# A change to a kernel

A Trainium2 kernel in Tile. Each change is traced through the code before it is run; then its result is given, and at the end why.

## The inputs

From the reference program:

~~~python
D_MODEL = 1024
BATCH = 1
SEQ = 256
DEPTH = 2
N_MIXERS = 2
N_A_LAYERS = (DEPTH + 1) // 2
N_B_LAYERS = DEPTH // 2
HGRN_EXPAND = 128
HGRN_HEADS = D_MODEL // HGRN_EXPAND
HGRN_FDIM = HGRN_HEADS * HGRN_EXPAND
HGRN_IDIM = D_MODEL // HGRN_HEADS
HGRN_CHUNK = 64
ATTN_HEADS = 8
ATTN_HEAD_DIM = D_MODEL // ATTN_HEADS
MOBA_BLOCK = 256
MOBA_TOPK = 3
MOBA_QCHUNK = 32
REL_BUCKETS = 32
REL_MAX_DISTANCE = 1024
D_FF = -(-(8 * D_MODEL) // (3 * 256)) * 256
RMS_EPS = 1e-6
kernel_name = "hgrn2_moba_interleaved_hybrid"
_drawn_inputs = setup_inputs
def setup_inputs(seed: int = 0) -> dict:
    key = jax.random.key(seed)
    ks = jax.random.split(key, 14)
    nrm = lambda k, shape, fan_in: jax.random.normal(k, shape, jnp.float32) * (fan_in ** -0.5)
    gain = lambda k, shape: 1.0 + 0.02 * jax.random.normal(k, shape, jnp.float32)
    return {
        "x": jax.random.normal(ks[0], (BATCH, SEQ, D_MODEL), jnp.float32),
        "norm_mix": gain(ks[1], (DEPTH, D_MODEL)),
        "norm_ffn": gain(ks[2], (DEPTH, D_MODEL)),
        "hgrn_w_in": nrm(ks[3], (N_A_LAYERS, D_MODEL, 2 * HGRN_FDIM + 2 * D_MODEL), D_MODEL),
        "hgrn_lb_logits": 1.0 + 0.1 * jax.random.normal(ks[4], (N_A_LAYERS + 1, HGRN_FDIM), jnp.float32),
        "hgrn_out_norm": gain(ks[5], (N_A_LAYERS, D_MODEL)),
        "hgrn_w_out": nrm(ks[6], (N_A_LAYERS, D_MODEL, D_MODEL), D_MODEL),
        "moba_w_in": nrm(ks[7], (N_B_LAYERS, D_MODEL, 3 * D_MODEL), D_MODEL),
        "moba_w_out": nrm(ks[8], (N_B_LAYERS, D_MODEL, D_MODEL), D_MODEL),
        "rel_bias_table": 0.5 * jax.random.normal(ks[9], (REL_BUCKETS, ATTN_HEADS), jnp.float32),
        "ffn_w13": nrm(ks[10], (DEPTH, D_MODEL, 2 * D_FF), D_MODEL),
        "ffn_w2": nrm(ks[11], (DEPTH, D_FF, D_MODEL), D_FF),
        "final_norm": gain(ks[12], (D_MODEL,)),
    }
def setup_inputs(seed=0):
    import zlib
    import numpy as np
    out = dict(_drawn_inputs(seed))
    spreads = {}
    factors = {'norm_mix': 3.82,
     'norm_ffn': 2.915,
     'hgrn_lb_logits': 6.041,
     'hgrn_out_norm': 4.554,
     'final_norm': 2.883}
    for name, (base, spread) in spreads.items():
        noise = np.random.default_rng([zlib.crc32(name.encode()), seed]).standard_normal(out[name].shape)
        drawn = base * np.exp(spread * noise) if base else spread * noise
        out[name] = __import__('jax').numpy.asarray(drawn.astype(out[name].dtype))
    for name, factor in factors.items():
        out[name] = (out[name] * factor).astype(out[name].dtype)
    return out
~~~

## The kernel

This version passes the check below. Parts that the changes do not touch are left out, as marked.

~~~python
from contextlib import ExitStack
import concourse.bass as bass
import concourse.tile as tile
from concourse import mybir
from concourse._compat import with_exitstack
from concourse.masks import make_identity
FT = mybir.dt.float32
FR = mybir.dt.float32r
I32 = mybir.dt.int32
U8 = mybir.dt.uint8
AF = mybir.ActivationFunctionType
OP = mybir.AluOpType
P = 128
S = 256
D = 1024
DFF = 2816
NH = 8
KT = D // P
FTN = DFF // P
EPS = 1e-6
SCALE = float(P) ** -0.5
MASKED = -1.0e30
MAGIC = 0x5F3759DF
CHUNK = 1024
# ... lines 25 to 31 stand in the diff
def quad(layer, k):
    return [("ffn_w2", layer, k + a, 512 * b, 512) for a, b in ((0, 1), (1, 0), (1, 1), (0, 0))]
def weight_plan():
    plan = []
# ... lines 36 to 42 left out
    def column(name, layer, c0, ks=range(KT)):
        for k in ks:
            plan.append((name, layer, k, c0, P))
# ... lines 46 to 55 left out
    def ffn(layer):
# ... lines 57 to 68 left out
        last = [(k, nh) for k in range(FTN - 4, FTN) for nh in range(2)]
        for k, nh in last if layer else sorted(last, key=lambda p: p[::-1]):
            plan.append(("ffn_w2", layer, k, 512 * nh, 512))
    token_major("hgrn_w_in", 2 * D)
# ... lines 73 to 79 stand in the diff
    for h in range(NH):
        column("moba_w_in", 0, P * h)
        column("moba_w_in", 0, D + P * h)
    all_rows("moba_w_out")
# ... lines 84 to 88 left out
class Buf:
    def __init__(self, ring):
        self.ring, self.tile, self.readers, self.writers, self.held = ring, None, [], [], False
    def __getitem__(self, i):
        return self.tile[i]
class Ring:
    def __init__(self, make, bufs):
        self.make, self.bufs, self.past = make, bufs, []
    def new(self, held=False):
# ... lines 98 to 103 stand in the diff
    def new(self, held=False):
        b = Buf(self)
        b.held = held
        return b
    def first(self, order):
        best = None
        for s in self.slots:
            t = None if not s[2] else 0.0 if s[1] is None else order.done(s[1])
            if t is not None and (best is None or t < best[0]):
                best = t, s
        return best
# ... lines 115 to 119 left out
class Order:
# ... lines 121 to 123 left out
    def __init__(self):
        self.clock = {"V": 0.0, "A": 0.0, "G": 0.0, "S": 0.0}
        self.now = 0.0
        self.tile = 0.0
        self.dma = 0.0
        self.wait = {"V": [], "A": [], "G": [], "S": [], "T": []}
        self.seq = 0
    def op(self, eng, cost, fn, reads=(), writes=(), alloc=(), due=0.0, nbytes=0, early=None):
        o = Op()
        o.early = self.EARLY if early is None else early
        o.after, o.lag = None, 0.0
        o.eng, o.cost, o.fn, o.alloc, o.nbytes = eng, cost, fn, tuple(alloc), nbytes
        o.due, o.end, o.seq = self.tile + due, None, self.seq
        self.seq += 1
        deps = []
        for b in reads:
            deps += b.writers
        for b in writes:
            deps += b.readers
        o.deps = [d for d in dict.fromkeys(deps)]
        for b in reads:
            b.readers.append(o)
        for b in tuple(writes) + o.alloc:
            b.writers.append(o)
        self.wait[eng].append(o)
        return o
# ... lines 150 to 222 left out
    def need(self, cond):
        for _ in range(20000):
# ... lines 225 to 235 left out
        raise RuntimeError([(o.eng, o.due, o.fn) for w in self.wait.values() for o in w][:20])
# ... lines 237 to 251 left out
    def flush(self):
        while any(self.wait.values()):
            self.pump()
            self.now += 25.0
def cv(n, fast=False):
    return ((n / 2 if fast else n) + 66) / 0.96
def ca(n, ptr=0):
    return n / 1.2 + 93 + 93 * ptr
def cg(n):
    return 150 + 2.1 * n
def ct(n):
    return 4 * max(n, P) / 2.4 + 3
MM = 109.2
@with_exitstack
def hybrid_trunk(ctx: ExitStack, tc: tile.TileContext, wts, xT, par, gfin, tab, onehot, masks, out):
    nc = tc.nc
    V, A, G, T = nc.vector, nc.scalar, nc.gpsimd, nc.tensor
    ctx.enter_context(tc.manual_schedule())
    sb = ctx.enter_context(tc.tile_pool(name="sb", bufs=1))
    ps = ctx.enter_context(tc.tile_pool(name="ps", bufs=4, space=bass.MemoryType.PSUM))
    dr = ctx.enter_context(tc.tile_pool(name="dr", bufs=1, space=bass.MemoryType.DRAM))
    od = Order()
    rings = {}
    def cut(b, off, *dims):
        t = b.tile if hasattr(b, "ring") else b
        return bass.AP(tensor=t.tensor, offset=t.offset + off, ap=[list(t.ap[0])] + [list(d) for d in dims])
    def ring(tag, shape, bufs, dt=FT):
        if tag not in rings:
            rings[tag] = Ring(lambda: sb.tile(shape, dt, name=tag, tag=tag, bufs=bufs), bufs)
        return rings[tag]
    def new(tag, shape, bufs=1, dt=FT, held=False):
        return ring(tag, shape, bufs, dt).new(held)
    def alias(tag, other, shape, dt=FT):
        o = rings[other]
        rings[tag] = Ring(lambda: sb.tile(shape, dt, name=tag, tag=other, bufs=o.bufs), o.bufs)
        rings[tag].past = o.past
    def lay_out():
        sb.tile([P, 96], FT, name="lead")
        for t in ("whi", "wlo"):
            ring(t, [P, SUB], NSUB, FR).make()
        sb.tile([P, 48], FT, name="gap")
# ... lines 293 to 301 stand in the diff
        return b
    for g in "AB":
        rings["ps" + g] = Ring(lambda g=g: ps.tile([P, 512], FT, name="ps" + g, tag=g, bufs=4), 4)
# ... lines 305 to 313 left out
    class Mark:
        def __init__(self, end):
            self.end = end
    def wrote(b):
        b.writers = [Mark(od.now)]
    plan = weight_plan()
    RAW, NSUB = 6, 6
    lay_out()
    rings["raw"] = Slots([sb.tile([P, SUB], FT, name=f"raw{i}") for i in range(RAW)])
# ... lines 323 to 334 left out
    subs, at, then = [], 0, []
# ... lines 336 to 339 left out
    for si, (_, n) in enumerate(segs):
# ... lines 341 to 372 left out
                ws["A"] = od.op("V", cv(n, True), lambda h=h, r=src, n=n: V.tensor_copy(h[:, :n], r[:, :n]), reads=[src], alloc=[h],
                      due=due - 10)
# ... lines 375 to 377 left out
            ov = od.op("V", cv(n), lambda h=h, lo=lo, r=src, o=o, n=n: V.tensor_tensor(
                lo[:, :n], r[:, o:o + n], h[:, :n].bitcast(FT), op=OP.subtract), reads=[src, h], alloc=[lo], due=due + .01)
# ... lines 380 to 392 left out
    diffs, sums, splits = {}, {}, []
# ... lines 394 to 399 left out
        od.op("V", cv(512), lambda: V.tensor_tensor(d.tile, a[:, :512], a[:, 512:], op=OP.subtract), reads=[a], alloc=[d],
              due=due - 1)
# ... lines 402 to 404 left out
        od.op("V", cv(SUB), lambda: V.tensor_tensor(halves(t.tile), halves(a.tile), cut(b, 512, (-512, 2), (1, 512)),
                                                    op=OP.add), reads=[a, b], alloc=[t],
              due=due - 8 if quads[si] == FTN - 6 else due + 1)
        if quads[si] == FTN - 6:
            od.op("V", cv(SUB), lambda: V.tensor_tensor(b.tile, a.tile, b.tile, op=OP.add), reads=[a], writes=[b],
                  due=due - 7).deps.append(loads[si + 1])
            return
        c0 = segs[si][0]
        od.op("G", 1000, lambda: nc.gpsimd.dma_start(b.tile, wts[c0 // CHUNK], accum_op=OP.add), writes=[b],
              nbytes=2 * 524288, due=due + 1)
    class Piece:
        def __init__(self, i, c, n):
            self.i, self.c, self.n = i, c, n
# ... lines 418 to 447 left out
    def mm(o, a, b, start=False, stop=False):
        T.matmul(o, a, b, start=start, stop=stop, skip_group_check=True)
    class X:
        def __init__(self, tag, k, bufs=2):
            self.h = new(f"{tag}h{k}", [P, S], bufs, FR, held=True)
            self.l = new(f"{tag}l{k}", [P, S], bufs, FR, held=True)
# ... lines 454 to 461 left out
        def free(self):
            for b in (self.h, self.l):
                b.held = False
                b.readers.append(Mark(od.now))
    def mm_w(o, w, x, start=False, stop=False):
        mm(o, w.hi, x.hi, start=start)
# ... lines 468 to 470 left out
        mm(o, w.hi, x.lo, stop=stop)
        od.main(MM, 1)
        od.pump()
    def mm_x(o, x, w, tt, start=False, stop=False, cost=2 * MM, tiles=2.0):
# ... lines 475 to 488 left out
    ones = ones128[:, 0:1]
# ... lines 490 to 494 left out
    for _ in range(8):
# ... lines 496 to 498 left out
    od.now = 1000.0
    pv = fixed("pv", [P, 8, KT])
    class Issued:
        def __init__(self, si):
            self.si = si
# ... lines 504 to 507 left out
    od.op("S", 60, lambda: A.dma_start(pv.tile, par), writes=[pv], nbytes=32768, due=-100)
# ... lines 509 to 519 left out
    bt = new("bt", [P, NH * 3 * P])
    bt.tile = bt.ring.make()
    def inside(tag, c0, n, bufs, b=bt):
        turn = [0]
        def make():
            turn[0] += 1
            c = c0 + n * ((turn[0] - 1) % bufs)
# ... lines 527 to 537 stand in the diff
    oh = fixed("oh", [33, NOH])
    tb = fixed("tb", [33, NH])
    V.memset(tb[32:33, :], MASKED)
    for z in (od.op("S", 60, lambda: nc.sync.dma_start(oh.tile, onehot), writes=[oh], nbytes=60000, due=100),
              od.op("S", 60, lambda: nc.sync.dma_start(tb[:32, :], tab), writes=[tb], nbytes=4000, due=100)):
        z.deps.append(Issued(13))
    gain = lambda i: pv[:, i, :]
    def split_x(x, k, g, due):
        hi, lo, h = x[k].h, x[k].l, hb[k]
        od.op("A", ca(S, 1), lambda: A.activation(hi.tile, hT[:, k, :], AF.Copy, scale=gain(g)[:, k:k + 1]),
              reads=[h, pv], alloc=[hi], due=due)
        od.op("V", 396, lambda: V.scalar_tensor_tensor(lo.tile, hT[:, k, :], gain(g)[:, k:k + 1], hi.tile.bitcast(FT),
                                                       op0=OP.mult, op1=OP.subtract),
              reads=[h, pv, hi], alloc=[lo], due=due + .1)
    class Stats:
        def __init__(self):
            self.acc = None
        def add(self, fn, n, bs, due):
            if self.acc is None:
                self.acc = a = new("sqacc", [P, 512], 2)
                od.op("A", ca(n), lambda: A.activation(a[:, :n], fn(), AF.Square), reads=bs, alloc=[a], due=due)
            else:
                a = self.acc
                s = new("sq", [P, 512], 2)
# ... lines 562 to 591 stand in the diff
            c = bank(g)
            def spread():
                for tt in range(2):
                    T.transpose(c[:, tt * P:tt * P + P], y[:, tt:tt + 1].to_broadcast([P, P]), ident)
            od.op("T", 220, spread, reads=[y], alloc=[c], due=due, early=700.0)
            self.row = r = new("rrow", [P, S], 2)
            od.op("A", ca(S), lambda: A.activation(r.tile, c[:, :S], AF.Copy), reads=[c], alloc=[r], due=due - 40)
# ... lines 599 to 603 left out
            od.op("V", cv(512), lambda: V.tensor_tensor(t.tile, flat(), row.tile.unsqueeze(1).to_broadcast([P, 2, S]),
                                                        op=OP.mult), reads=[b, row], alloc=[t], due=due)
            od.op("V", cv(512), lambda: V.tensor_tensor(h2, t.tile, h2, op=OP.add), reads=[t], writes=hb[2 * i:2 * i + 2], due=due)
        else:
            od.op("V", cv(512), lambda: V.tensor_tensor(h2, flat(), h2, op=OP.add), reads=[b], writes=hb[2 * i:2 * i + 2], due=due)
# ... lines 609 to 624 left out
        for kk in ks:
# ... lines 626 to 653 left out
    def feature_major(name, layer, c0, x, g):
        b = main_bank(g)
        for k in range(KT):
            mm_w(b[:, :S], piece(name, layer, k, c0, P), x[k], start=(k == 0), stop=(k == KT - 1))
        wrote(b)
        b.held = False
        return b
    st0 = Stats()
    x0 = {k: X("x", k) for k in range(KT)}
    for k in range(KT):
        split_x(x0, k, 0, 8 * k - 5)
    for i in range(4):
# ... lines 666 to 672 stand in the diff
        od.op("V", 80, lambda i=i: V.tensor_tensor(le[:, i], gain(5 + i), lbm.tile, op=OP.subtract), reads=[lbm],
              writes=[le], due=50)
    od.op("A", 110, lambda: A.activation(le.tile, le.tile, AF.Exp), reads=[le], writes=[le], due=50)
    od.op("V", 80, lambda: V.tensor_tensor(lbm.tile, le[:, 0], le[:, 1], op=OP.add), reads=[le], writes=[lbm], due=60)
    od.op("V", 120, lambda: V.reciprocal(lbm.tile, lbm.tile), reads=[lbm], writes=[lbm], due=60)
# ... lines 678 to 683 stand in the diff
        hi, lo = xs[k].h, xs[k].l
        due = 72 + 1.5 * k
        od.op("V", 396, lambda: V.scalar_tensor_tensor(f.tile, hT[:, k, :], gain(0)[:, k:k + 1], st0.row.tile,
                                                       op0=OP.mult, op1=OP.mult), reads=[st0.row, hb[k]],
              alloc=[f], due=due)
        od.op("A", ca(S), lambda: A.activation(hi.tile, f.tile, AF.Copy), reads=[f], alloc=[hi], due=due)
        od.op("V", cv(S), lambda: V.tensor_tensor(lo.tile, f.tile, hi.tile.bitcast(FT), op=OP.subtract),
              reads=[f, hi], alloc=[lo], due=due)
    for k in range(KT):
        scaled_x(k)
    ii = new("ii", [P, 2, D])
    ii.tile = ii.ring.make()
    ii.ring.past.append(ii)
    def evac_i(nh, tt, b):
        od.op("A", ca(512, 1), lambda: A.activation(ii[:, tt, 512 * nh:512 * nh + 512], b[:, :], AF.Copy,
                                                    scale=st0.col[:, tt:tt + 1]),
# ... lines 700 to 705 left out
        od.op("G", 300, lambda t=t: G.memset(t.tile, 0.0), writes=[t], due=0)
    us = {}
    sto = Stats()
    def normed(h, b, due):
        if h:
            return b, lambda: b[:, :S]
        t = new("xsf", [P, S], 3)
# ... lines 713 to 724 stand in the diff
            b = bank("A", held=True)
            r = Ring(lambda: b.tile, 1)
            user = Buf(r)
            user.readers, user.writers = b.readers, b.writers
            r.past.append(user)
            scored[i] = b, r, user
            return b
        b, r, _ = scored[i]
# ... lines 733 to 757 stand in the diff
                  reads=[f], alloc=[k2], due=7)
            for m in (1, 2, 4, 8, 16, 32):
                a, t = self.tot[m], new(f"tot{2 * m}", [P, S // (2 * m)], 2)
                self.tot[2 * m] = t
                def prod(a=a, t=t):
                    v = a.tile.rearrange("p (b z) -> p b z", z=2)
                    G.tensor_tensor(t.tile, v[:, :, 0], v[:, :, 1], op=OP.mult)
                od.op("G", cg(S // (2 * m)), prod, reads=[a], alloc=[t], due=8)
# ... lines 766 to 900 stand in the diff
                  reads=[b3], writes=[pm], due=due)
            far = pm.writers[-1]
            def s0e():
                v = b0[:, :384].rearrange("p (a y x) -> p a y x", a=2, y=3)[:, :, 0:3:2]
# ... lines 905 to 910 left out
            self.pm = pm
            if before:
                before.result()
# ... lines 914 to 965 stand in the diff
    banks = [main_bank("B") for _ in range(4)]
    for k in range(KT):
        out_rows("hgrn_w_out", 0, k, us, banks, KT, lambda i: residual(i, banks[i], x1, 2, st1, sto.row, 4 * i))
# ... lines 969 to 977 left out
    od.op("A", ca(P), lambda: A.activation(heads(tbh.tile), many, AF.Copy), reads=[tb], alloc=[tbh], due=40)
    od.op("V", cv(P), lambda: V.tensor_tensor(heads(tbl.tile), many, heads(tbh.tile.bitcast(FT)), op=OP.subtract),
          reads=[tb, tbh], alloc=[tbl], due=40)
    od.op("A", ca(NOH), lambda: A.activation(ohr.tile, oh.tile, AF.Copy), reads=[oh], alloc=[ohr], due=40)
# ... lines 982 to 989 left out
    od.op("G", 1000, lambda: G.dma_start(scr, e.tile), reads=[e], writes=[scr_b], nbytes=4 * P * NOH, due=80)
# ... lines 991 to 997 left out
    at = [si for si, (c0, _) in enumerate(segs) if c0 >= c][0] + 26
    tables = [(r, 64, 1, rows(r, 1, 64)) for r in range(0, P, 64)]
    tables += [(r, REP, j, rows(off - r, NOH - 1, REP)) for r in range(0, P, REP) for j, off in ((0, 255), (2, 511))]
    for i, (r, n, j, src) in enumerate(tables):
# ... lines 1002 to 1032 left out
        for half in range(2):
# ... lines 1034 to 1043 left out
        def __init__(self, layer, x, stats, main, places, quadrants, turns, also=None):
# ... lines 1045 to 1049 left out
            od.op("V", 80, lambda: V.tensor_scalar(self.minus.tile, stats.col.tile, -1.0, None, op0=OP.mult),
                  reads=[stats.col], alloc=[self.minus], due=20)
# ... lines 1052 to 1086 left out
                od.op("A", ca(512), lambda b=b: A.activation(g.tile, b[:, :], AF.Copy), reads=[b], alloc=[g], due=0)
# ... lines 1088 to 1240 left out
    def evac_v(nh, tt, b):
# ... lines 1242 to 1251 left out
        od.op("A", ca(512, 1), lambda: A.activation(vv[:, tt, 512 * nh:512 * nh + 512], b[:, :], AF.Copy,
                                                    scale=st2.col[:, tt:tt + 1]), reads=[b, st2.col], writes=[vv], due=4)
    token_major("moba_w_in", 2 * D, x2, "A", evac_v, 1, (("hi", "hi"), ("hi", "lo"), ("lo", "hi")))
# ... lines 1255 to 1261 stand in the diff
        od.op("V", cv(S), lambda: V.tensor_tensor(k.tile, kb[:, :S], st2.row.tile, op=OP.mult), reads=[kb, st2.row],
              alloc=[k], due=4)
        od.op("A", ca(S), lambda: A.activation(kh.tile, k.tile, AF.Copy), reads=[k], alloc=[kh], due=5)
# ... lines 1265 to 1275 left out
        def scores():
            mm(b[:, P:384], qs[:, :P], kh.tile, start=True)
            mm(b[:, P:384], qs[:, P:], kh.tile)
            mm(b[:, P:384], qs[:, :P], kl.tile)
            mm(b[:, :P], q[:, :P], k[:, :P], stop=True)
# ... lines 1281 to 1305 left out
        def values():
            w = vsplit[h]
            mm(b3[:, :S], w[:, :P], ph.tile, start=True)
            mm(b3[:, :S], w[:, P:], ph.tile)
            mm(b3[:, :S], w[:, :P], pl.tile)
            mm(b3[:, P:S], vv[:, 1, hs], pt(slice(0, P)), stop=True)
# ... lines 1312 to 1349 left out
    FIN = ((1, 0, 256), (0, 0, 512), (1, 256, 256))
    class Final:
        def __init__(self, tt):
            self.tt = tt
            self.y = new("raw", [P, SUB], RAW)
            self.g = new("raw", [P, SUB], RAW)
            self.s = new("fs", [P, 3], 2)
# ... lines 1357 to 1464 left out
~~~

## The check

Each version is built for the chip and then run in the instruction-level simulator with its race detector on. The run must end, and the outputs must be finite and agree with the reference within bounds. A version can fail by a data race, a semaphore race, a deadlock, NaN or inf, wrong values, a read of memory that it has not written, or a refusal by the build. The simulator fills memory that was never written with NaN and refuses most reads of bytes that still belong to an earlier tile. Tile gives a tile its slot at its first write; tiles of one tag take their slots in the order in which the code first writes them, while other ready work may be reordered; a deadlock over slots is found when the kernel is built.

## Change 1, to the kernel above

~~~diff
--- before.py
+++ after.py
@@ -25,7 +25,6 @@
 SUB = 1024
 FIRST = (512, 512, 512, 512)
 LEVELS = (2, 4, 8, 16)
-JOINT = {4: 20, 8: 24, 16: 32, 32: 48, 64: 0}
 EVEN = slice(56, 56 + P)
 NOH = 640
 BUCKET_STARTS = tuple(range(17)) + (21, 27, 35, 46, 59, 77, 99, 128, 166, 216)
@@ -73,7 +72,9 @@
     for h in range(NH):
         column("hgrn_w_in", 0, D + P * h)
         column("hgrn_w_in", 0, P * h)
-        column("hgrn_w_in", 0, 3 * D + P * h)
+        if h:
+            column("hgrn_w_in", 0, 3 * D + P * h - P)
+    column("hgrn_w_in", 0, 4 * D - P)
     all_rows("hgrn_w_out")
     ffn(0)
     token_major("moba_w_in", 2 * D)
@@ -98,6 +99,14 @@
         b = Buf(self)
         b.held = held
         return b
+class Past(list):
+    def __init__(self, base):
+        self.base = base
+    def __len__(self):
+        return list.__len__(self) + len(self.base)
+    def __getitem__(self, i):
+        n = list.__len__(self)
+        return list.__getitem__(self, i) if -i <= n else self.base[i + n]
 class Slots:
     def __init__(self, tiles):
         self.slots = [[t, None, True] for t in tiles]
@@ -293,9 +302,11 @@
         for k in range(KT):
             for part in "hl":
                 ring(f"x{part}{k}", [P, S], 2, FR).make()
-        for m in (1, 2, 4, 8, 16, 32, 64):
+        for m in (1, 2):
             for part in "qk":
                 ring(f"{part}{m}", [P, S], 2).make()
+        for m in (4, 8, 16, 32, 64):
+            ring(f"kq{m}", [P, 512], 2).make()
     def fixed(tag, shape, dt=FT):
         b = new(tag, shape, 1, dt)
         b.tile = b.ring.make()
@@ -527,11 +538,14 @@
             return b.tile[:, c:c + n]
         rings[tag] = Ring(make, bufs)
         return c0 + n * bufs
-    at = inside("so", 0, S, 3)
-    at = inside("xsf", at, S, 3)
-    at = inside("q128", at + 24, P, 2)
-    at = inside("k128", at + 32, P, 2)
+    inside("so", 0, S, 6)
+    at = inside("xsf", 3 * S, S, 3)
+    at = inside("cross", at + 56, P, 2)
     pm_at = at + 40
+    at = pm_at + 6 * P
+    for m in (4, 8, 16, 32, 64):
+        at = inside(f"tot{m}", at, S // m, 2)
+    small_at = at
     mk = fixed("mk", [P, NMK], U8)
     o = od.op("S", 60, lambda: nc.sync.dma_start(mk.tile, masks), writes=[mk], nbytes=NMK * P, due=65)
     o.deps.append(Issued(11))
@@ -562,30 +576,31 @@
                 od.op("A", ca(n), lambda: A.activation(s[:, :n], fn(), AF.Square), reads=bs, alloc=[s], due=due)
                 od.op("V", cv(n), lambda: V.tensor_tensor(a[:, :n], a[:, :n], s[:, :n], op=OP.add),
                       reads=[s, a], writes=[a], due=due)
-        def add_half(self, i, fn, bs, due):
-            c = slice(i % 2 * S, i % 2 * S + S)
-            if i % 2 == 0:
-                self.part = new(*(("sqacc", [P, 512], 2) if self.acc is None else ("sq", [P, 512], 2)))
-            s = self.part
-            od.op("A", ca(S), lambda: A.activation(s[:, c], fn(), AF.Square), reads=bs if i % 2 == 0 else [*bs, s],
-                  due=due, **(dict(alloc=[s]) if i % 2 == 0 else dict(writes=[s])))
-            if i % 2 and self.acc is None:
-                self.acc = s
-            elif i % 2:
-                a = self.acc
-                od.op("V", cv(512), lambda: V.tensor_tensor(a.tile, a.tile, s.tile, op=OP.add), reads=[s, a], writes=[a],
-                      due=due)
         def finish(self, g, due, pow_cost=500):
             a = self.acc
             b = bank(g)
             od.op("V", cv(S), lambda: V.tensor_tensor(a[:, :S], a[:, :S], a[:, S:], op=OP.add), reads=[a], writes=[a],
                   due=due)
+            self.sums(a, b, due)
+            self.root(b, 0, g, due, pow_cost)
+        def sums(self, a, b, due):
             def sums():
                 for tt in range(2):
                     mm(b[:, tt:tt + 1], a[:, tt * P:tt * P + P], ones, start=(tt == 0), stop=True)
             od.op("T", 430, sums, reads=[a], alloc=[b], due=due, early=700.0)
+        def root(self, b, at, g, due, pow_cost=500):
             v = new("nv", [P, 2], 2)
-            od.op("V", 80, lambda: V.tensor_scalar(v.tile, b[:, :2], 1.0 / D, EPS, op0=OP.mult, op1=OP.add),
+            src = lambda: b[:, :2]
+            if at:
+                t, src = new("sq", [P, 512], 2), lambda: t[:, :2]
+                od.op("A", ca(2 * NH), lambda: A.activation(t[:, :2 * NH], b[:, at:at + 2 * NH], AF.Copy), reads=[b], alloc=[t],
+                      due=due - 40)
+                def total():
+                    for n in (NH, NH // 2, NH // 4):
+                        V.tensor_tensor(t[:, :n], t[:, :n], t[:, n:2 * n], op=OP.add)
+                od.op("V", 400, total, reads=[t], writes=[t], due=due - 40)
+                b = t
+            od.op("V", 80, lambda: V.tensor_scalar(v.tile, src(), 1.0 / D, EPS, op0=OP.mult, op1=OP.add),
                   reads=[b], alloc=[v], due=due - 40)
             self.col = y = new("ny", [P, 2], 4)
             od.op("G", pow_cost, lambda: G.tensor_tensor(y.tile, v.tile, mhalf, op=OP.pow), reads=[v], alloc=[y], due=due)
@@ -666,7 +681,11 @@
         st0.add(lambda i=i: hT[:, 2 * i:2 * i + 2, :].rearrange("p j t -> p (j t)"), 512,
                 [*hb[2 * i:2 * i + 2], x0[2 * i].h], 16 + 8 * i)
     st0.finish("A", 15)
-    lbm, le, lb, oml = (fixed(n, [P, KT]) if n != "le" else fixed(n, [P, 2, KT]) for n in ("lbm", "le", "lb", "oml"))
+    lbm, le, lb, oml = (Buf(None) for _ in range(4))
+    for i, t in enumerate((lbm, lb, oml)):
+        t.tile = bt.tile[:, small_at + KT * i:small_at + KT * i + KT]
+    le.tile = bt.tile[:, small_at + 3 * KT:small_at + 5 * KT].rearrange("p (i k) -> p i k", i=2)
+    assert small_at + 5 * KT <= NH * 3 * P, small_at
     od.op("V", 80, lambda: V.tensor_tensor(lbm.tile, gain(5), gain(6), op=OP.max),
           reads=[pv, x0[3].l], writes=[lbm], due=50)
     for i in range(2):
@@ -678,6 +697,9 @@
     od.op("V", 80, lambda: V.tensor_tensor(lb.tile, le[:, 0], lbm.tile, op=OP.mult), reads=[le, lbm], writes=[lb], due=60)
     od.op("V", 80, lambda: V.tensor_scalar(oml.tile, lb.tile, -1.0, 1.0, op0=OP.mult, op1=OP.add), reads=[lb],
           writes=[oml], due=60)
+    od.op("V", 80, lambda: V.tensor_scalar(oml.tile, oml.tile, 0.5, None, op0=OP.mult), reads=[oml], writes=[oml], due=60)
+    od.op("V", 80, lambda: V.tensor_tensor(lb.tile, lb.tile, oml.tile, op=OP.add), reads=[lb, oml], writes=[lb], due=60)
+    od.op("V", 80, lambda: V.tensor_scalar(pv[:, 4, :], pv[:, 4, :], 0.5, None, op0=OP.mult), reads=[pv], writes=[pv], due=60)
     xs = {k: X("x", k) for k in range(KT)}
     def scaled_x(k):
         f = new("xsf", [P, S], 3)
@@ -713,12 +735,15 @@
         od.op("V", cv(S), lambda: V.tensor_tensor(t.tile, b[:, :S], st0.row.tile, op=OP.mult), reads=[b, st0.row],
               alloc=[t], due=due)
         return t, lambda: t.tile
-    turn = [rings["k16"].make() for _ in range(2)]
-    def alternate():
-        turn.append(turn.pop(0))
-        return turn[1]
-    rings["k16"].make = alternate
-    zeroed = od.op("G", 1400, lambda: [G.memset(t, 0.0) for t in turn], due=0)
+    def two(ring, of=lambda t: t):
+        turn = [of(ring.make()) for _ in range(2)]
+        def alternate():
+            turn.append(turn.pop(0))
+            return turn[1]
+        ring.make = alternate
+        return turn
+    zeros = list(two(rings["q1"]))
+    zeroed = od.op("G", 1400, lambda: [G.memset(t, 0.0) for t in zeros], due=0)
     scored = {}
     def score_bank(h, i):
         if h == 0:
@@ -733,25 +758,26 @@
         u = r.new()
         scored[i] = b, r, u
         return u
+    def part(o, keys, moving, g, start=True, stop=True):
+        T.matmul(o, keys[:, 32 * g:32 * g + 32], moving, start=start, stop=stop, skip_group_check=True,
+                 tile_position=(0, 32 * g))
     class Core:
         def __init__(self, h, before):
             self.h, self.before = h, before
             self.f = new("ff", [P, S], 2)
-            self.so = new("so", [P, S], 3)
-            self.Q = {m: new(f"q{m}", [P, S], 2) for m in (4, 8, 16, 32, 64)}
-            self.even = new("q2", [P, S], 2)
-            self.k1 = new("k1", [P, S], 2)
-            self.K = {m: new(f"k{m}", [P, S], 2) for m in (2, 4, 8, 16, 32)}
-            self.K[64], self.kk = new("k128", [P, P], 2), new("k64", [P, S], 2)
+            self.so = new("so", [P, S], 6)
+            self.KQ = {m: new(f"kq{m}", [P, 512], 2) for m in (4, 8, 16, 32, 64)}
+            self.even, self.k1, self.k2 = new("q2", [P, S], 2), new("k1", [P, S], 2), new("k2", [P, S], 2)
+            self.kz, self.cross = new("q1", [P, S], 2), new("cross", [P, P], 2)
             self.tot = {1: self.f}
         def forget(self, b):
             h, f = self.h, self.f
             b, src = normed(h, b, 6)
             sg = new("sgf", [P, S], 2)
-            od.op("A", ca(S), lambda: A.activation(sg.tile, src(), AF.Sigmoid), reads=[b], alloc=[sg], due=6)
+            od.op("A", ca(S), lambda: A.activation(sg.tile, src(), AF.Tanh, scale=0.5), reads=[b], alloc=[sg], due=6)
             od.op("A", ca(S, 2), lambda: A.activation(f.tile, sg.tile, AF.Identity, scale=oml[:, h:h + 1],
                                                       bias=lb[:, h:h + 1]), reads=[sg, oml, lb], alloc=[f], due=6)
-            k1, k2 = self.k1, self.K[2]
+            k1, k2 = self.k1, self.k2
             od.op("A", ca(P), lambda: A.activation(k1[:, :P].rearrange("p (a t) -> p a t", a=2), first(f, 1), AF.Identity,
                                                    scale=-1.0, bias=1.0), reads=[f], alloc=[k1], due=7)
             od.op("A", ca(P), lambda: A.activation(second(k2, 1), second(f, 1), AF.Identity, scale=-1.0, bias=1.0),
@@ -766,135 +792,123 @@
         def query(self, b):
             f = self.f
             b, src = normed(self.h, b, 6)
-            sg = new("sgq", [P, S], 3)
-            self.mov = mov = new("mov", [P, 512], 2)
+            self.mov = mov = new("mov", [P, 512], 4)
             plain = lambda: mov[:, P:384].rearrange("p (a z t) -> p a z t", a=2, z=2)
             par = lambda t: t.rearrange("p (a t z) -> p a z t", a=2, z=2)
-            od.op("A", ca(S), lambda: A.activation(sg.tile, src(), AF.Sigmoid), reads=[b], alloc=[sg], due=6)
-            od.op("V", cv(S), lambda: V.tensor_tensor(plain(), par(src()), par(sg.tile), op=OP.mult),
-                  reads=[b, sg], alloc=[mov], due=6)
+            od.op("A", ca(S), lambda: A.activation(plain(), par(src()), AF.Silu), reads=[b], alloc=[mov], due=6)
             k1, ev = self.k1, self.even
             od.op("G", cg(P), lambda: G.tensor_tensor(
                 ev[:, EVEN].rearrange("p (a t) -> p a t", a=2), cut(mov, P, (192, 2), (1, 64)),
                 k1[:, :P].rearrange("p (a t) -> p a t", a=2), op=OP.mult), reads=[mov, k1], alloc=[ev], due=8)
             for n, m in enumerate((1, 2, 4, 8, 16, 32, 64)):
                 self.step(m, 9 + 3 * n)
-            self.scores(30)
         def gate(self, b):
             so = self.so
-            b, src = normed(self.h, b, 12)
-            od.op("A", ca(S), lambda: A.activation(so.tile, src(), AF.Sigmoid), reads=[b], alloc=[so], due=12)
+            od.op("A", ca(S), lambda: A.activation(so.tile, b[:, :S], AF.Tanh, scale=0.5), reads=[b], alloc=[so], due=12)
         def step(self, m, due):
-            Q, K, tot = self.Q, self.K, self.tot[m]
-            if m < 64:
-                k, kn = self.k1 if m == 1 else K[2], K[2]
-                n = P // m
-                bc = lambda z: cut(tot, z, (n + 1 - 2 * z, 2), (2, n // 2), (0, m))
-                if m == 1:
-                    q, pair = self.mov, self.tot[2]
-                    od.op("V", cv(P), lambda: V.tensor_tensor(
-                        cut(q, 0, (385, 2), (64, 2), (2, 32)), cut(q, P, (192, 2), (1, 2), (2, 32)),
-                        cut(tot, 0, (P + 1, 2), (2, 2), (4, 32)), op=OP.mult), reads=[q, tot], writes=[q], due=due)
-                    od.op("V", cv(P), lambda: V.tensor_tensor(
-                        cut(q, 1, (383, 2), (64, 2), (2, 32)), cut(q, 192, (64, 2), (1, 2), (2, 32)),
-                        cut(pair, 0, (64, 2), (1, 2), (2, 32)), op=OP.mult), reads=[q, pair], writes=[q], due=due)
-                    od.op("V", cv(P), lambda: V.tensor_tensor(
-                        first(kn, 1), k[:, :P].rearrange("p (a t) -> p a t", a=2), second(tot, 1), op=OP.mult),
-                        reads=[k, tot], writes=[kn], due=due).deps.append(kn.writers[0])
-                    return
-                elif m == 2:
-                    q, qn = self.mov, Q[4]
-                    of = lambda z: cut(q, 64 * z, (448 - P * z, 2), (2, 32), (1, 2))
-                else:
-                    q, qn = Q[m], Q[2 * m]
-                    of = lambda z: (first, second)[z](q, m)
-                od.op("V", cv(P), lambda: V.tensor_tensor(second(qn, m), of(1), bc(0), op=OP.mult), reads=[q, tot],
-                      alloc=[qn], due=due)
-                o = od.op("A", ca(P), lambda: A.activation(first(qn, m), of(0), AF.Copy), reads=[q], writes=[qn],
-                          due=due + .1)
-                o.deps.append(qn.writers[0])
-                kk, kn = self.kk, K[2 * m]
-                if m == 2:
-                    od.op("V", cv(P), lambda: V.tensor_tensor(first(kk, m), first(k, m), bc(1), op=OP.mult),
-                          reads=[k, tot], alloc=[kk], due=due)
-                    o = od.op("A", ca(P), lambda: A.activation(second(kk, m), second(k, m), AF.Copy), reads=[k],
-                              writes=[kk], due=due + .1)
-                    o.deps.append(kk.writers[0])
-                else:
-                    od.op("V", cv(P), lambda: V.tensor_tensor(first(kk, m), first(kk, m), bc(1), op=OP.mult),
-                          reads=[kk, tot], writes=[kk], due=due)
+            tot, k2 = self.tot[m], self.k2
+            n = P // m
+            if m == 1:
+                q, pair, k = self.mov, self.tot[2], self.k1
+                od.op("V", cv(P), lambda: V.tensor_tensor(
+                    cut(q, 0, (385, 2), (64, 2), (2, 32)), cut(q, P, (192, 2), (1, 2), (2, 32)),
+                    cut(tot, 0, (P + 1, 2), (2, 2), (4, 32)), op=OP.mult), reads=[q, tot], writes=[q], due=due)
+                od.op("V", cv(P), lambda: V.tensor_tensor(
+                    cut(q, 1, (383, 2), (64, 2), (2, 32)), cut(q, 192, (64, 2), (1, 2), (2, 32)),
+                    cut(pair, 0, (64, 2), (1, 2), (2, 32)), op=OP.mult), reads=[q, pair], writes=[q], due=due)
+                od.op("V", cv(P), lambda: V.tensor_tensor(
+                    first(k2, 1), k[:, :P].rearrange("p (a t) -> p a t", a=2), second(tot, 1), op=OP.mult),
+                    reads=[k, tot], writes=[k2], due=due).deps.append(k2.writers[0])
+            elif m == 2:
+                k, q, y, d = k2, self.mov, self.KQ[4], ((2 * m, 64 // m), (1, m))
+                o = od.op("V", cv(P), lambda: V.tensor_tensor(
+                    cut(y, 0, (384 + m, 2), *d), first(k, m), cut(tot, 1, (n - 1, 2), (2, n // 2), (0, m)), op=OP.mult),
+                    reads=[k, tot], alloc=[y], due=due)
+                od.op("V", cv(P), lambda: V.tensor_tensor(
+                    cut(y, S + m, (-P - m, 2), *d), cut(q, 64, (320, 2), (2, 32), (1, 2)),
+                    cut(tot, 0, (n + 1, 2), (2, n // 2), (0, m)), op=OP.mult), reads=[q, tot], writes=[y],
+                    due=due).after = o
+                od.op("A", ca(P), lambda: A.activation(cut(y, m, (384 - m, 2), *d), second(k, m), AF.Copy), reads=[k],
+                      writes=[y], due=due + .1).after = o
+                od.op("A", ca(P), lambda: A.activation(
+                    cut(y, S, (m - P, 2), *d), cut(q, 0, (448, 2), (2, 32), (1, 2)), AF.Copy), reads=[q], writes=[y],
+                    due=due + .1).after = o
+            elif m < 64:
+                x, y, d = self.KQ[m], self.KQ[2 * m], ((2 * m, P // m), (1, m))
+                o = od.op("V", cv(S), lambda: V.tensor_tensor(
+                    cut(y, 0, (S + m, 2), *d), cut(x, 0, (S + m, 2), *d), cut(tot, 1, (-1, 2), (2, n), (0, m)), op=OP.mult),
+                    reads=[x, tot], alloc=[y], due=due)
+                od.op("A", ca(S), lambda: A.activation(cut(y, m, (S - m, 2), *d), cut(x, m, (S - m, 2), *d), AF.Copy),
+                      reads=[x], writes=[y], due=due + .1).after = o
                 if m == 8:
-                    at = lambda t: cut(t, 0, (4 * m, 32 // m), (P + 2 * m, 2), (1, 2 * m))
-                    od.op("A", ca(P), lambda: A.activation(at(kn), at(kk), AF.Copy), reads=[kk], alloc=[kn],
-                          due=due + .2).deps.append(zeroed)
-                    return
-                od.op("A", ca(P), lambda: A.activation(
-                    joint(kn, 2 * m).rearrange("p (b z i) -> p b z i", z=2, i=2 * m),
-                    cut(kk, 0, (4 * m, 32 // m), (P + 2 * m, 2), (1, 2 * m)), AF.Copy), reads=[kk], alloc=[kn], due=due + .2)
-                return
-            self.q128 = q = new("q128", [P, P], 2)
-            Q, k = Q[64], self.kk
-            def last():
-                A.activation(q[:, :64], Q[:, P:192], AF.Copy, scale=tot[:, 3:4])
-                A.activation(q[:, 64:], Q[:, 192:], AF.Copy)
-                A.activation(k[:, :64], k[:, :64], AF.Copy, scale=tot[:, 1:2])
-            od.op("A", 3 * ca(64) + 186, last, reads=[Q, k, tot], writes=[k], alloc=[q], due=due)
+                    kz, e = self.kz, (1, 16)
+                    od.op("A", ca(P), lambda: A.activation(cut(kz, 0, (32, 4), (P + 16, 2), e), cut(y, 0, (32, 4), (400, 2), e),
+                                                           AF.Copy), reads=[y], alloc=[kz], due=due + .2).deps.append(zeroed)
+            else:
+                x, c = self.KQ[64], self.cross
+                od.op("V", cv(P), lambda: V.tensor_tensor(
+                    c.tile.rearrange("p (a t) -> p a t", a=2), cut(x, 0, (P, 2), (1, 64)), cut(tot, 1, (2, 2), (0, 64)),
+                    op=OP.mult), reads=[x, tot], alloc=[c], due=due)
         def scores(self, due):
-            h, Q, K, mov = self.h, self.Q, self.K, self.mov
+            h, KQ, k2, mov = self.h, self.KQ, self.k2, self.mov
             pm = pms[h % 2]
             moff = {2: 2 * P, 4: 3 * P, 8: 4 * P}
             def take(m, src):
                 d = ((2 * m, 64 // m), (1, m))
                 V.copy_predicated(cut(pm, m, (S - m, 2), *d), cut(mk, moff[m], (64, 2), (m, 64 // m), (1, m)), src)
-            def part(o, keys, moving, g, n):
-                T.matmul(o, keys[:, n * g:n * g + n], moving, start=True, stop=True, skip_group_check=True,
-                         tile_position=(0, n * g))
             def level(b, c, m):
-                keys = joint(K[m], m)
+                x = KQ[m]
                 for g in range(4):
-                    z, j, p = g % 2, g // 2, b[32 * g:32 * g + 32, :]
-                    if m == 32:
-                        at, to = m + 96 * z + 64 * j, 2 * P * z + 64 * j + m * (1 - z)
-                        part(p[:, to:to + m], keys, Q[m][:, at:at + m], g, m)
-                    elif m == 16:
+                    p, k = b[32 * g:32 * g + 32, :], 32 * g
+                    z, j = (g % 2, g // 2) if m == 32 else (g // 2, 0)
+                    if m == 16:
                         for z in range(2):
-                            at, to = m + 32 * g + (P - m) * z, 2 * P * z + 32 * g + m * (1 - z)
-                            part(p[:, to:to + m], K[m][:, P * z:P * z + P], Q[m][:, at:at + m], g, 32)
+                            at = 32 * g + m * (1 - z)
+                            part(p[:, 2 * P * z + at:2 * P * z + at + m], self.kz[:, P * z:P * z + P],
+                                 x[:, S - P * z + at:S - P * z + at + m], g)
+                    elif m > 16:
+                        at = 64 * j + m * (1 - z)
+                        part(p[:, 2 * P * z + at:2 * P * z + at + m], x[:, 384 * z:384 * z + P],
+                             x[:, S - P * z + at:S - P * z + at + m], g)
                     else:
-                        part(cut(p, c + 16 * g, (64, 2), (m, 16 // m), (1, m)), keys,
-                             cut(Q[m], m + 32 * g, (P - m, 2), (2 * m, 16 // m), (1, m)), g, 32)
+                        for z in range(2):
+                            part(cut(p, c + 64 * z + 16 * g, (m, 16 // m), (1, m)), x[:, 384 * z:384 * z + P],
+                                 cut(x, S - P * z + k + m * (1 - z), (2 * m, 16 // m), (1, m)), g)
             b0, b, b3 = (score_bank(h, i) for i in range(3))
-            ev, keys, before = self.even, K[64], self.before
+            self.sums, ev, before = b, self.even, self.before
+            earlier = before and before.before
             def products():
                 for a, (c, to) in enumerate(((64, 64), (S, 192))):
                     for g in range(4):
-                        part(cut(b0[32 * g:32 * g + 32, :], to + 16 * g, (64, 2), (1, 16)), K[2][:, a * P:a * P + P],
-                             cut(mov, c + 16 * g, (P, 2), (1, 16)), g, 32)
+                        part(cut(b0[32 * g:32 * g + 32, :], to + 16 * g, (64, 2), (1, 16)), k2[:, a * P:a * P + P],
+                             cut(mov, c + 16 * g, (P, 2), (1, 16)), g)
                 for g in range(4):
                     part(cut(b0[32 * g:32 * g + 32, :], 16 * g, (320, 2), (1, 16)), ones128,
-                         cut(ev, EVEN.start + 16 * g, (64, 2), (1, 16)), g, 32)
+                         cut(ev, EVEN.start + 16 * g, (64, 2), (1, 16)), g)
                 for i, m in enumerate((4, 8)):
                     level(b, P * i, m)
-                for m in (16, 32):
+                for m in (16, 32, 64):
                     level(b3, 0, m)
-                for z in range(2):
-                    to = 2 * P * z + 64 * (1 - z)
-                    part(b3[64 * z:64 * z + 64, to:to + 64], keys, Q[64][:, 64 + 64 * z:P + 64 * z], z, 64)
-                mm(b3[:, P:2 * P], self.kk[:, :P], self.q128.tile, start=True, stop=True)
+                for g in range(4):
+                    keys = self.cross if g < 2 else KQ[64]
+                    part(b3[32 * g:32 * g + 32, P:192], keys, self.cross[:, 64:], g)
+                    part(b3[32 * g:32 * g + 32, 192:S], keys, KQ[64][:, 192:S], g)
+                if earlier:
+                    earlier.squares(b)
                 if before:
                     before.values()
-            reads = [ev, mov, self.kk, self.q128, *K.values(), *Q.values()]
+            reads = [ev, mov, k2, self.kz, self.cross, *KQ.values()]
             kw = dict(reads=reads, alloc=[b0, b, b3]) if h else dict(reads=reads, writes=[b0, b, b3])
             if before:
                 before.b4 = score_bank(h - 1, 3)
-                kw["reads"] += [ii, before.pm]
+                kw["reads"] += [ii, before.pm] + ([earlier.sq] if earlier else [])
                 kw["alloc"].append(before.b4)
             if h == 0:
                 for t in (b0, b, b3):
                     od.op("A", ca(384), lambda t=t: A.activation(t[:, :3 * P], pm.tile.rearrange("p a t -> p (a t)"), AF.Copy),
                           reads=[pm], alloc=[t], due=due - 25)
-            o = od.op("T", 1600, products, due=due, early=2800.0, **kw)
-            o.lag = 1200.0
+            o = od.op("T", 1600, products, due=due, early=2800.0 if h < 4 else 1500.0, **kw)
+            o.lag = 1200.0 if h < 4 else 600.0
             if h == 0:
                 o.deps += b0.writers[:1] + b.writers[:1] + b3.writers[:1]
             od.op("A", ca(3 * P), lambda: A.activation(pm.tile.rearrange("p a t -> p (a t)"), b3[:, :3 * P], AF.Copy),
@@ -914,52 +928,86 @@
         def values(self):
             pm, b4 = self.pm, self.b4
             hs = slice(self.h * P, self.h * P + P)
-            mm(b4[:, :S], ii[:, 0, hs], pm[:, 0:2, :].rearrange("p a t -> p (a t)"), start=True)
-            mm(b4[:, P:S], ii[:, 1, hs], pm[:, 2, :], stop=True)
+            for g in range(4):
+                part(b4[32 * g:32 * g + 32, :S], ii[:, 0, hs], pm[:, 0:2, :].rearrange("p a t -> p (a t)"), g, stop=False)
+            for g in range(4):
+                part(b4[32 * g:32 * g + 32, P:S], ii[:, 1, hs], pm[:, 2, :], g, start=False)
+        def squares(self, b):
+            for tt in range(2):
+                for g in range(4):
+                    c = 384 + 2 * self.h + tt
+                    part(b[32 * g:32 * g + 32, c:c + 1], self.sq[:, P * tt:P * tt + P], ones, g)
         def finish(self):
-            self.b4 = score_bank(self.h, 3)
-            od.op("T", ct(S) + ct(P), self.values, reads=[ii, self.pm], alloc=[self.b4], due=0)
+            self.b4, b, last = score_bank(self.h, 3), self.sums, self.before
+            def values():
+                self.values()
+                last.squares(b)
+            od.op("T", 700, values, reads=[ii, self.pm, last.sq], writes=[b], alloc=[self.b4], due=0,
+                  early=700.0)
             self.result()
+            od.op("T", 300, lambda: self.squares(b), reads=[self.sq], writes=[b], due=0)
         def result(self):
             h, so, b4 = self.h, self.so, self.b4
-            due = 30
+            due = 14
             us[h] = X("x", h)
             hi, lo = us[h].h, us[h].l
             u = new("u", [P, S], 3)
-            od.op("V", 396, lambda: V.scalar_tensor_tensor(u.tile, b4[:, :S], gain(4)[:, h:h + 1], so.tile, op0=OP.mult,
-                                                           op1=OP.mult), reads=[b4, so], alloc=[u], due=due)
-            sto.add_half(h, lambda: b4[:, :S], [b4], due)
-            od.op("A", ca(S), lambda: A.activation(hi.tile, u.tile, AF.Copy), reads=[u], alloc=[hi], due=due)
-            od.op("V", cv(S), lambda: V.tensor_tensor(lo.tile, u.tile, hi.tile.bitcast(FT), op=OP.subtract),
-                  reads=[u, hi], alloc=[lo], due=due)
+            od.op("V", 396, lambda: V.scalar_tensor_tensor(u.tile, so.tile, 1.0, b4[:, :S], op0=OP.add, op1=OP.mult), reads=[b4, so], alloc=[u], due=due)
+            self.sq = sq = new("sq", [P, 512], 2)
+            od.op("A", ca(S), lambda: A.activation(sq[:, :S], b4[:, :S], AF.Square), reads=[b4], alloc=[sq], due=due)
+            g = gain(4)[:, h:h + 1]
+            od.op("A", ca(S, 1), lambda: A.activation(hi.tile, u.tile, AF.Copy, scale=g), reads=[u, pv], alloc=[hi], due=due)
+            od.op("V", cv(S), lambda: V.scalar_tensor_tensor(lo.tile, u.tile, g, hi.tile.bitcast(FT), op0=OP.mult,
+                                                             op1=OP.subtract), reads=[u, hi], alloc=[lo], due=due)
     for i, (tag, n, pad) in enumerate((("sgf", S, 16), ("ff", S, 48), ("mov", 512, 56))):
         sb.tile([P, pad], FT, name=f"gap{i}")
         ring(tag, [P, n], 2).make()
+    r, turn = rings["mov"], []
+    r.bufs = 4
+    def four(make=r.make):
+        turn.append(len(turn) % 4)
+        return make() if turn[-1] < 2 else sb.tile([P, 512], FT, name="yt", tag="yt", bufs=2)
+    r.make = four
     first = lambda b, m: cut(b, 0, (P + m, 2), (2 * m, 64 // m), *[(1, m)][:m - 1])
-    joint = lambda b, m: b[:, JOINT[m]:JOINT[m] + P]
     second = lambda b, m: cut(b, m, (P - m, 2), (2 * m, 64 // m), *[(1, m)][:m - 1])
     c = None
     for h in range(NH):
-        c = Core(h, c)
+        last, c = c, Core(h, c)
         xx = xs if h else x0
         c.forget(feature_major("hgrn_w_in", 0, D + P * h, xx, "B"))
         c.query(feature_major("hgrn_w_in", 0, P * h, xx, "B"))
-        c.gate(feature_major("hgrn_w_in", 0, 3 * D + P * h, xx, "B"))
+        if last:
+            last.gate(feature_major("hgrn_w_in", 0, 3 * D + P * (h - 1), xs, "B"))
+        c.scores(22 if h else 30)
         if h == 0:
             for k in range(KT):
                 x0[k].free()
+    c.gate(feature_major("hgrn_w_in", 0, 3 * D + P * (NH - 1), xs, "B"))
     c.finish()
+    for k in range(KT):
+        xs[k].free()
+    sto.root(c.sums, 384, "A", 40)
     for b, _, u in scored.values():
         b.readers += u.readers + u.writers
         b.held = False
-    for k in range(KT):
-        xs[k].free()
-    sto.finish("A", 40)
+    rings["mov"].bufs = 2
     ring("yt", [P, 2, S], 2)
     for n, m in enumerate((1, 2, 4, 8, 16, 32, 64)):
-        alias(f"hh{n}", f"q{m}", [P, S], FR)
-        alias(f"hl{n}", f"k{m}", [P, S], FR)
+        if m < 4:
+            alias(f"hh{n}", f"q{m}", [P, S], FR)
+            alias(f"hl{n}", f"k{m}", [P, S], FR)
+            continue
+        pair = []
+        def half(i, pair=pair, m=m, turn=None):
+            if not pair:
+                pair += [sb.tile([P, 512], FR, name=f"kq{m}", tag=f"kq{m}", bufs=2) for _ in range(2)]
+            turn.append(turn.pop(0))
+            return pair[turn[0]][:, S * i:S * i + S]
+        for i, hl in enumerate("hl"):
+            rings[f"h{hl}{n}"] = r = Ring(lambda i=i, half=half, turn=[0, 1]: half(i, turn=turn), 2)
+            r.past = Past(rings[f"kq{m}"].past)
     alias("lg", "mov", [P, 512])
+    alias("kf", "ff", [P, S])
     alias("pt", "sq", [P, 512])
     x1 = {k: X("x", k) for k in range(KT)}
     st1 = Stats()
@@ -1255,7 +1303,7 @@
     ao = {}
     def attend(h, qb, kb):
         hs = slice(h * P, h * P + P)
-        q, k = new("sgf", [P, S], 2), new("ff", [P, S], 2)
+        q, k = new("sgf", [P, S], 2), new("kf", [P, S], 2)
         kh, kl, qs, ph, pl = (rings[f"hl{i}"].new() for i in range(1, 6))
         od.op("V", 396, lambda: V.scalar_tensor_tensor(q.tile, qb[:, :S], SCALE, st2.row.tile, op0=OP.mult, op1=OP.mult),
               reads=[qb, st2.row], alloc=[q], due=2)
~~~

### Trace

1. The hunks in diff order.
- `JOINT` is dropped.
- `weight_plan`: the gate column moves one head later.
- `Past`: a list that falls back on a base list.
- `lay_out`: q4..q64 and k4..k64 become `kq4`..`kq64`, [P, 512], 2 slots each.
- `bt` is re-cut: `so` 6 slots, `xsf`, `cross`, `tot4`..`tot64`, small constants.
- `Stats`: `add_half` goes; `sums` and `root` are split out of `finish`.
- `oml`, `lb` and `pv[:, 4]` are rescaled for Tanh.
- `two` and `zeros` act on ring `q1`.
- `Core`: new steps, `part` products, `squares`, `result`.
- `mov` gets 4 slots, two of them under tag `yt`; then `hh`/`hl` rings over `kq`, and alias `kf`.

2. Does the weight order match its consumer? The plan gives f0, q0, f1, q1, gate0, ..., f7, q7, gate6, then `4 * D - P`. The loop calls `forget(h)`, `query(h)`, `last.gate` at `3 * D + P * (h - 1)`, and ends at 3D + 896 = 4D − 128. They are equal. Every gate uses `xs`, which already carries the row scale, so `b[:, :S]` without `normed` is right for head 0 too.

3. Tanh arithmetic. sigmoid(x) = 0.5 + 0.5 tanh(x/2). `oml` is halved, then `lb + oml` is stored, so f = (oml/2)·tanh + lb + oml/2. The `lb` addition reads the halved `oml` through its writers. The output is (tanh + 1)·b4·(g/2), with `pv[:, 4, :]` halved; `hi` lists `pv` among its reads, and `lo` follows `hi`. Silu replaces x·sigmoid(x). All of it agrees.

4. `bt` in columns. `so` takes 0..1535, `xsf` 768..1535, `cross` 1592..1847, pm 1888..2655. The tot slots take 2·(64+32+16+8+4) = 248, up to 2903; small constants 2904..2943. The limit is 3072, so the assert holds.
Do `so` slots 3 to 5 clobber `xsf`? `xsf` serves `scaled_x` (8 uses) and head 0's two `normed` calls. Slot 3 is first written by gate 3, after head 4's f and q matmuls. Those need `xs`, hence all the `scaled_x` work, and head 0's Tanh and Silu stand heads earlier in due order. The overlap is dead by then.

5. Layout of `kq`. Step m = 2: K offsets 0 and 384+2 (first blocks), 2 and 384 (second); Q offsets 256+2 and 128, 256 and 130. So K0 is at 0, Q1 at 128, Q0 at 256, K1 at 384. The four APs fill all 512 columns.
Step m = 4, n = 32: `cut(y, 0, (260, 2), (8, 32), (1, 4))` covers even blocks of 0..255 and odd blocks of 256..511. The factor `cut(tot, 1, (-1, 2), (2, 32), (0, 4))` is the odd totals for the first and the even ones for the second. K0 even by tile 0 odd, Q1 even by tile 1 odd, Q0 odd by tile 0 even, K1 odd by tile 1 even: the same pairing as the removed `bc(0)` and `bc(1)`. The ACT copy at 4 and 256 is the exact complement. Step 32 has n = 4, likewise.

6. Are the products the removed ones?
- m = 16, g = 1, z = 0: kz[:, 32:64], Q at 256+48, output 48..63. z = 1: Q at 128+32, output 256+32.
- m = 32, g = 3: z = 1, j = 1, keys 384+96, Q 128+64, output 256+64; the old `to` gives 256+64.
- m = 64: g = 0, 1 give output 64..127; g = 2, 3 give 256..319. Same as before.
- Cross: `cross` holds K0[0:64]·tot[1] and Q1[0:64]·tot[3]; keys 64..127 come from `KQ[64]` unchanged. Four quadrants times two column halves fill b3[:, 128:256].
- m = 4, 8: rows outside the level's pairs hold finite products, as the joint keys gave, and the masked copy selects.
`part` uses column tiles only (row position 0); the Trainium skill's PSUM page allows different column tiles to write one bank at once.

7. `kz` unwritten columns: `zeros` memsets both `q1` tiles, and the copy writes only 16 columns of each 32, with `.deps.append(zeroed)`. Copy source 400 = 384+16, K1 odd blocks; destination 144 = 128+16. Closed.

8. `values` by quadrants: four matmuls with start over columns 0..255, then four without over 128..255. The Trainium skill's PSUM page says a starting matmul clears the bits of its bank and written quadrants only, so quadrant g's bits stay set for its second matmul. The sum is right.

9. `squares` in the bank of levels 4 and 8: column 384 + 2h + tt, 16 columns, while levels use 0..255 and head 0's seed 0..383. Every write there has start and nothing accumulates, so clearing bits leaves the data.
Is every column written before `root` copies 384..399? Products of h = 2..7 write cores 0..5, `finish` writes core 6 beside `values`, the last op core 7. `r = Ring(lambda: b.tile, 1)` keeps one tile across heads. The folding 8, 4, 2 sums the heads and leaves tt in columns 0 and 1.
`sq` has two slots: sq(h−1) takes the slot of sq(h−3), whose reader `products` of h−1 was queued earlier. `root` takes core 6's slot, read by `values`. No cycle.

10. `root` asks for `bank("A")` while the four A banks are held. Does it deadlock? `od.op` only appends to `self.wait`; no pump stands between `sto.root` and `b.held = False`. The release loop then adds `u.readers`, which now include the copy of 384..399, so the order chosen is the needed one.

11. `so` before `result`: `last.gate` precedes `c.scores`, which calls `before.result()`; head 7's gate precedes `finish`. The `us` tiles take x0's slots, freed after head 0.

12. `mov` over `yt`: turns 0, 1 are mov and 2, 3 yt, repeating; bytes equal, 2048 each. `bufs = 2` is restored before `alias("lg", "mov")`. Then for the next tile of tag `mov` past[-2] is head 6, later than heads 4 and 5, which hold that tag's slots. The residual's `yt` comes after the output projection, which needs head 7's result. Closed.

13. `Past`: at n = 0, index −2 gives base[-2], head 6; at n = 1, base[-1], head 7. `half` returns `pair[1]` first, then `pair[0]`; the first written takes the slot released by head 6. Each of hh and hl owns its `turn`, and halves do not overlap. The users of `past` and `.after` in `Order` are left out, so nothing is concluded from them.

14. Space: ten k/q rings of 2 × 1 KiB become five of 2 × 2 KiB, equal. The tot rings and constants shrink; `yt` already existed. Operands: V's `u` has one PSUM input, Pool touches only SBUF, negative steps lie in later dims only.

15. No fault is met. The riskiest new access is the read of columns 384..399 of a bank that later starts keep clearing; it closes on the single tile per ring and on starts that clear bits, not data. Left-out users of removed names remain the uncertainty. The forecast is a pass.

Verdict before the run: it passes the check (chance of passing: 76 in 100).

### Result

The version read memory that it had not written, or went out of bounds.

~~~text
RuntimeError: Attempt to read data for sbuf tensor sq_2342 (id: 288) accessed memory that's potentially conflicting with
  - sq_257 (line 289, id: 54)
~~~

## Trying a fix

The read was made through `sq_2342`, a late `sq` tile, and touched bytes still owned by `sq_257`, an earlier tile of that tag; line 289 and id 54 belong to `sq_257`, id 288 to `sq_2342`. In `root`, the copy's lambda reads `b[:, at:at + 2 * NH]`, but `od.op` only queues it. The added line `b = t` then rebinds `b`, so when the lambda runs, `b` is `t`. With `at` 384 it reads columns 384 to 399 of the `sq` tile, of which it writes only 0 to 15. The operation's `reads=[b]` was evaluated earlier and still names the bank. A repair can fix the lambda's source to the bank when it is created. Binding it there leaves the later `tensor_scalar` dependency on `t` intact.

~~~diff
--- before.py
+++ after.py
@@ -594,5 +594,5 @@
             if at:
                 t, src = new("sq", [P, 512], 2), lambda: t[:, :2]
-                od.op("A", ca(2 * NH), lambda: A.activation(t[:, :2 * NH], b[:, at:at + 2 * NH], AF.Copy), reads=[b], alloc=[t],
+                od.op("A", ca(2 * NH), lambda b=b: A.activation(t[:, :2 * NH], b[:, at:at + 2 * NH], AF.Copy), reads=[b], alloc=[t],
                       due=due - 40)
                 def total():
~~~

The default argument keeps the PSUM bank, so the copy reads the 16 columns that `squares` wrote for eight heads, and the three additions leave the two token columns. No tile, wait or byte is added. The other new lambdas in `root`, `result` and `finish` capture names that are not rebound. What remains open lies after this read: the `Past` rings, `half` tiles and `kf`, which rest partly on left-out lines and may hide a second fault. Chance of passing: 80 in 100.

The patched version passed the check.

The run bears out the cause: with the bank bound in `lambda b=b:`, the whole check passes. The patched version was not run on a chip. The patch cures the fault: the copy now reads the head sums from PSUM instead of its own tile. It adds no wait and gives up no part of the change. One sentence of the try is too broad: in `root`, `src = lambda: b[:, :2]` also captures the `b` that is rebound. With `at` set, `src` is replaced before it is called, so nothing reads through that lambda. The printed code shows no other place that needs the same mend.

## Why change 1 failed

By Python's closure rule a lambda looks up a captured name when it is called, and `od.op` only stores it with `self.wait[eng].append(o)`. A rebinding later in the same function therefore changes the operand, while `reads=[b]`, evaluated at once, stays right.

Before the change, `finish` was safe: its queued lambda read `b[:, :2]`, and `b` was not assigned again.

A chip would be harmed too (not run). By the code the eight head sums would never be read, and the output norm would be formed from leftover SBUF words.

The trace in hindsight. Step 9 went wrong, and step 10, though true in what it concludes, passed over the fault. Step 9 asks whether every column is written "before `root` copies 384..399" and follows the writers of the PSUM bank. It assumes that the captured `b` still means that bank when the copy is issued. Step 10 states that "`od.op` only appends to `self.wait`", which is the deciding fact, but uses it only for the release of the banks. Its remark that `u.readers` include the copy holds for the dependency record, not for the operand.

The printed code showed the fault: the assignment stands in the same function as the lambda, and the lambda has no default for the name. Nearby lambdas whose names change, such as `lambda t=t:` and `lambda i=i:`, do bind them. Without `at`, `b` is not rebound, so `st0.finish` is safe in the patched version and was safe before it.

Step 15 then named this very read as the riskiest access and closed it on reasons about the bank.

To carry over. Where operations are queued as lambdas and issued later, check each name that a queued lambda captures for an assignment that can run before the lambda is called, the next pass of a loop included. A dependency list evaluated at once can name the right buffer while the lambda reads another.
